# A change to a kernel

A Trainium2 kernel in raw Bass. Each change is traced through the code before it is run; then its result is given, and at the end why.

## The inputs

From the reference program:

~~~python
D_MODEL = 2048
BATCH = 1
SEQ = 512
DEPTH = 1
GRID_W = 64
CTX_LEN = 256
N_MIXERS = 4
NORM_EPS = 1e-6
D_FF = 4 * D_MODEL
N_ADA = 6
FNO_GROUPS = 4
GMLP_CHUNK = 128
GMLP_HEADS = 16
GMLP_WIDTH = D_MODEL
DIFF_HEADS = 8
DIFF_HEAD_DIM = D_MODEL // DIFF_HEADS // 2
DIFF_BLOCK_Q = 128
ROPE_THETA = 10000.0
GLA_HEADS = 4
GLA_DK = D_MODEL // 2
GLA_DV = D_MODEL
GLA_DK_HEAD = GLA_DK // GLA_HEADS
GLA_DV_HEAD = GLA_DV // GLA_HEADS
GLA_GATE_RANK = 16
GLA_TAU = 16.0
GLA_CHUNK = 64
GLA_IN = 2 * GLA_DK + 2 * GLA_DV + 2 * GLA_GATE_RANK
kernel_name = 'hybrid_interleaved_fourier_gmlp_diffattn_gla_dit'
_drawn_inputs = setup_inputs
def setup_inputs(seed: int = 0) -> dict:
    key = jax.random.key(seed)
    keys = iter(jax.random.split(key, 32))
    f32 = jnp.float32
    d = D_MODEL
    def nrm(shape, scale):
        return jax.random.normal(next(keys), shape, f32) * scale
    def gain(shape):
        return 1.0 + 0.05 * jax.random.normal(next(keys), shape, f32)
    n_a, n_b, n_c, n_d = (_layer_count(m) for m in range(N_MIXERS))
    return {
        'x': nrm((BATCH, SEQ, d), 1.0),
        'c': nrm((BATCH, d), 1.0),
        'ctx': nrm((BATCH, CTX_LEN, d), 1.0),
        'c_ctx': nrm((d,), 1.0),
        'w_ada': nrm((DEPTH, d, N_ADA * d), 0.5 * d ** -0.5),
        'b_ada': nrm((DEPTH, N_ADA * d), 0.02),
        'g_norm_mix': gain((DEPTH, d)),
        'g_norm_ffn': gain((DEPTH, d)),
        'w_ffn_in': nrm((DEPTH, d, D_FF), d ** -0.5),
        'w_ffn_out': nrm((DEPTH, D_FF, d), D_FF ** -0.5),
        'g_final': gain((d,)),
        'fno_w_out': nrm((n_a, d, d), d ** -0.5),
        'gmlp_w_in': nrm((n_b, d, 2 * GMLP_WIDTH), d ** -0.5),
        'gmlp_ln_g': gain((n_b, GMLP_WIDTH)),
        'gmlp_ln_b': nrm((n_b, GMLP_WIDTH), 0.02),
        'gmlp_w_s': nrm((n_b, GMLP_HEADS, GMLP_CHUNK, GMLP_CHUNK), GMLP_CHUNK ** -0.5),
        'gmlp_b_s': gain((n_b, GMLP_HEADS, GMLP_CHUNK)),
        'gmlp_w_out': nrm((n_b, GMLP_WIDTH, d), GMLP_WIDTH ** -0.5),
        'diff_w_in': nrm((n_c, d, 3 * d), d ** -0.5),
        'diff_lambda': nrm((n_c, 4, DIFF_HEAD_DIM), 0.1),
        'diff_subln_g': gain((n_c, 2 * DIFF_HEAD_DIM)),
        'diff_w_out': nrm((n_c, d, d), d ** -0.5),
        'gla_w_in': nrm((n_d, d, GLA_IN), d ** -0.5),
        'gla_w_gate_up': nrm((n_d, 2, GLA_GATE_RANK, GLA_DK), GLA_GATE_RANK ** -0.5),
        'gla_b_gate': nrm((n_d, 2, GLA_DK), 0.1),
        'gla_norm_g': gain((n_d, GLA_DV_HEAD)),
        'gla_w_out': nrm((n_d, GLA_DV, d), GLA_DV ** -0.5),
    }
def setup_inputs(seed=0):
    import zlib
    import numpy as np
    out = dict(_drawn_inputs(seed))
    spreads = {}
    factors = {'g_norm_mix': 4.867, 'g_norm_ffn': 3.326}
    for name, (base, spread) in spreads.items():
        noise = np.random.default_rng([zlib.crc32(name.encode()), seed]).standard_normal(out[name].shape)
        drawn = base * np.exp(spread * noise) if base else spread * noise
        out[name] = jnp.asarray(drawn.astype(out[name].dtype))
    for name, factor in factors.items():
        out[name] = (out[name] * factor).astype(out[name].dtype)
    return out
~~~

## The kernel

This version passes the check below. Parts that the changes do not touch are left out, as marked.

~~~python
import math
from contextlib import ExitStack
import numpy as np
import concourse.bass as bass
from concourse import mybir
def fourier_ffn_block(nc, x, c, w_ada, vectors, bias_rows, g_final, w_mix, w_ffn_in, w_ffn_out,
                      seq_table, cos_table, sin_table, identity, out):
    F32, F32R = mybir.dt.float32, mybir.dt.float32r
    ALU, ACT = mybir.AluOpType, mybir.ActivationFunctionType
    P = 128
    N, D = x.shape
    FF = w_ffn_in.shape[1]
    TT = N // P
    DT = D // P
    GROUPS = 4
    GD = D // GROUPS
    GT = GD // P
    FT = 3
    HALF = N // 2
    COLS = 512
    UK = 4
    UNIT = UK * COLS
    DB = D // COLS
    CH = 1024
    CHUNKS = FF // CH
    HT = CH // P
    RAW = 4
    WS = 2
    EPS = 1e-6
    NORM = 1.0 / math.sqrt(N * GD)
    assert N == GD == COLS and D == UNIT
    AHEAD = 5
    SHIFT1, SCALE1, GATE1, SHIFT2, SCALE2, GATE2 = range(6)
# ... lines 34 to 44 left out
    HB = CH // COLS
    up_units = [("up", g, q) for g in range(HB) for q in range(DT // UK)]
# ... lines 47 to 49 left out
    UP_END = [1 + max(j for j, w in enumerate(chunk_units) if w[:2] == ("up", g)) for g in range(HB)]
    DOWN_END = [1 + max(j for j, w in enumerate(chunk_units) if w[:2] == ("down", d)) for d in range(DB)]
    LAST_SCALE = DT - AHEAD
    MODS1 = 5
    MODS_READY = MODS1 + 3
    per_up = DT // len(up_units)
    FIRST_CHUNK = len(units)
# ... lines 57 to 59 left out
    LATER = len(units)
    CU = len(chunk_units)
    assert CU % RAW == 0 and CU % WS == 0 and len(mix_units) % WS == 0
    MU = len(mix_units)
# ... lines 64 to 69 left out
    def unit_at(chunk, j):
        if isinstance(chunk, int) and chunk == 0:
            return position[("c0",) + chunk_units[j]]
        return (chunk - 1) * CU + (LATER + j)
    def slot_of(chunk, j):
        return unit_at(0, j) % RAW if isinstance(chunk, int) and chunk == 0 else (LATER + j) % RAW
    fills = [0] * RAW
# ... lines 77 to 80 left out
    def full_at(chunk, j):
        if isinstance(chunk, int) and chunk == 0:
            return filled[unit_at(0, j)]
        return (chunk - 1) * (16 * CU // RAW) + (fills[(LATER + j) % RAW] + 16 * (j // RAW + 1))
# ... lines 85 to 88 left out
    with ExitStack() as ctx:
        top = [nc.sbuf_base + (-nc.sbuf_base) % 32]
        def region(words):
            at = top[0]
            top[0] += (4 * words + 31) // 32 * 32
            assert top[0] <= nc.sbuf_usable_end
            return at
        def place(name, shape, dt, at, skip=0):
            return nc.alloc_sbuf_tensor_at(name, shape, dt, offset=at + 4 * skip)
        at_x, at_acts, at_hid, at_w = (region(TT * D), region(2 * DT * N), region(2 * HT * N),
                                       region(2 * WS * UNIT))
        at_raw, at_gate, at_acc, at_tmp = region(RAW * UNIT), region(D), region(D), region(D)
        xres = place("xres", [P, TT, D], F32, at_x)
        acts = place("acts", [P, DT, 2, N], F32R, at_acts)
        fo = place("fo", [P, DT, 2, N], F32R, at_acts)
        spec = place("spec", [P, DT, N], F32, at_acts, skip=DT * N)
        hid = place("hid", [P, HT, 2, N], F32R, at_hid)
        seqt = place("seqt", [P, 2, TT, N], F32R, at_hid)
        modp = place("modp", [P, 2, 2, GT, N], F32R, at_hid)
        acc_b = place("acc_b", [P, D], F32, at_hid, skip=2 * HT * N - D)
        normed = place("normed", [P, TT, D], F32, at_hid)
        wsp = place("wsp", [P, WS, 2, UK, COLS], F32R, at_w)
        xsp = place("xsp", [P, 2, 2, TT, GD], F32R, at_w)
        cost = place("cost", [P, 2, GT, 3 * P], F32R, at_w)
        sint = place("sint", [P, 2, GT, 2 * P], F32R, at_gate)
        raw = place("raw", [P, RAW, UNIT], F32, at_raw)
        gate = place("gate", [P, D], F32, at_gate)
        acc_a = place("acc_a", [P, D], F32, at_acc)
        rows = place("rows", [P, 2, COLS], F32, at_acc)
        gfin = place("gfin", [P, D], F32, at_acc)
        gained = place("gained", [P, TT, D], F32, at_acts)
# ... lines 120 to 122 left out
        gated = place("gated", [P, TT, COLS], F32, at_tmp)
# ... lines 124 to 126 left out
        def small(name, shape):
            words = int(np.prod(shape[1:]))
            return place(name, shape, F32, region(words))
        ident = small("ident", [P, P])
# ... lines 131 to 148 left out
        inv = small("inv", [P, 3, TT])
        brow = gate[0:1, :]
        banks = ctx.enter_context(nc.psum_tensor("banks", [P, 8, COLS], F32))
        def sem(name):
            return ctx.enter_context(nc.semaphore(name))
# ... lines 154 to 177 left out
        gain_done = sem("gain_done")
# ... lines 179 to 183 left out
        four_done, four_hi, four_lo = sem("four_done"), sem("four_hi"), sem("four_lo")
        mirrored = sem("mirrored")
        gate_ready = sem("gate_ready")
        w_hi, w_lo, w_used = sem("w_hi"), sem("w_lo"), sem("w_used")
        y_read = sem("y_read")
        x_updated = sem("x_updated")
        norm_done = sem("norm_done")
        h2_turned = sem("h2_turned")
        hmod_done, h2_hi, h2_lo = sem("hmod_done"), sem("h2_hi"), sem("h2_lo")
        h_relu, h_square, h_hi, h_lo = sem("h_relu"), sem("h_square"), sem("h_hi"), sem("h_lo")
        gfin_in = sem("gfin_in")
        y_normed, y_scaled = sem("y_normed"), sem("y_scaled")
        stored = sem("stored")
        HALVES = 2 * HB
        Y1 = DB
        block = ctx.enter_context(nc.Block())
        @block.sync
        def _(sp):
# ... lines 202 to 216 left out
            def consumed(w):
                if w[0] == "ada" and w[1] in (SCALE1, SHIFT1):
                    return gemv_pe, (w[1] == SHIFT1) * DT + w[2] + 1
                if w[0] == "ada":
                    return gemv_step, ada_order.index(w) + 1
                if w in table_order:
                    return table_ready, table_order.index(w) + 1
                return w_lo, weight_order.index(w) + 1
            def load(w, slot, chunk=0):
                src = unit_source(w, chunk)
                dst = raw[:, slot, :]
                if len(src.shape) == 3:
                    dst = dst[:, 0:src.shape[1] * src.shape[2]].rearrange("p (a n) -> p a n", a=src.shape[1])
                sp.dma_start(dst, src).then_inc(raw_full[slot], 16)
            for t in range(TT):
                sp.dma_start(xres[:, t, :], x[t * P:(t + 1) * P, :]).then_inc(x_in[t], 16)
            for u, w in enumerate(units):
                if u >= RAW:
                    sp.wait_ge(*consumed(units[u - RAW]))
                load(w, u % RAW)
            with sp.Fori(1, CHUNKS) as chunk:
                for j, w in enumerate(chunk_units):
                    sp.wait_ge(w_lo, chunk * CU + (MU + j - RAW + 1))
                    load(w, slot_of(chunk, j), chunk)
            for t in range(1, TT, 2):
                sp.wait_ge(y_normed, t // 2 + 1)
                sp.dma_start(out[t * P:(t + 1) * P, :], xres[:, t, :]).then_inc(stored, 16)
        @block.gpsimd
        def _(pool):
            pool.wait_ge(chan_sum, GROUPS * 2)
            pool.dma_start(brow, bias_rows[0:1, :]).then_inc(brow_in, 16)
            pool.wait_ge(x_updated, DB)
            pool.dma_start(brow, bias_rows[1:2, :]).then_inc(brow_in, 16)
            pool.wait_ge(col_sum, 4)
            pool.dma_start(gfin[:, :], g_final.to_broadcast([P, D])).then_inc(gfin_in, 16)
        @block.scalar
        def _(act):
            act.dma_start(ident[:, :], identity).then_inc(const_in, 16)
            act.dma_start(vecs[:, :], vectors).then_inc(const_in, 16)
            act.dma_start(c_rows[:, :], c).then_inc(const_in, 16)
            act.wait_ge(vec_ready, 1)
            nc.scalar.activation(c_exp[:, :], c_t[:, :], ACT.Exp, scale=-1.0).then_inc(exp_done, 1)
            def root(stage):
                act.wait_ge(mean_done, stage + 1)
                nc.scalar.activation(rms[:, stage, :], mean[:, stage, :], ACT.Sqrt).then_inc(rms_done, 1)
            for t in range(TT):
                act.wait_ge(x_in[t], 16)
# ... lines 264 to 269 left out
            def table_high(dst, w):
                u = position[w]
                act.wait_ge(raw_full[u % RAW], filled[u])
                words = dst.shape[1] * dst.shape[2]
                nc.scalar.activation(dst, raw[:, u % RAW, 0:words].rearrange("p (a n) -> p a n", a=dst.shape[1]),
                                     ACT.Copy).then_inc(table_hi, 1)
            def evacuate_spec(d):
                act.wait_ge(spec_sum, d + 1)
                nc.scalar.activation(spec[:, d, :], banks[:, d % 4, :], ACT.Copy).then_inc(spec_done, 1)
                if d == LAST_SCALE:
                    rows_of(0)
            def rows_of(i):
                act.wait_ge(gemv_pe, DT * (i + 1))
                nc.scalar.activation(rows[:, i, :], banks[:, 4 + i, :], ACT.Copy).then_inc(rows_out, 1)
            def spec_high(g):
                act.wait_ge(mod_step, 3)
                if g >= 2:
                    act.wait_ge(chan_sum, 2 * (g - 1))
                for d in range(GT * g, GT * (g + 1)):
                    nc.scalar.activation(modp[:, (g + 1) % 2, 0, d % GT, :], spec[:, d, :], ACT.Copy,
                                         scale=mods[:, SCALE1, d:d + 1]).then_inc(modp_hi, 1)
            for q in range(GROUPS):
                if q >= 2:
                    act.wait_ge(spec_sum, GT * (q - 1))
                for t in range(TT):
                    nc.scalar.activation(xsp[:, q % 2, 0, t, :], xres[:, t, q * GD:(q + 1) * GD], ACT.Copy,
                                         scale=inv[:, 0, t:t + 1]).then_inc(xhi_done, 1)
                if q == 0:
                    table_high(seqt[:, 0, :, :], ("seq",))
# ... lines 299 to 309 left out
            for g in range(GROUPS):
                for h in range(2):
# ... lines 312 to 315 left out
                    if s >= 2:
                        act.wait_ge(four_done, FT * (g - 1) + (1 if h == 0 else FT))
                    nc.scalar.activation(odd[:, h, 1:HALF], banks[:, 2 * h + 1, 1:HALF], ACT.Copy)\
                        .then_inc(odd_done, 1)
# ... lines 320 to 332 left out
            rows_of(1)
            def weight_high(slot, full, ws, used):
                act.wait_ge(raw_full[slot], full)
                if used is not None:
                    act.wait_ge(w_used, used)
                nc.scalar.activation(wsp[:, ws, 0, :, :], raw[:, slot, :].rearrange("p (a n) -> p a n", a=UK),
                                     ACT.Copy).then_inc(w_hi, 1)
            for n, w in enumerate(mix_units):
# ... lines 341 to 346 left out
                if n == 4:
                    act.wait_ge(col_sum, 1)
                    nc.scalar.activation(gate[:, :].rearrange("p (a n) -> p a n", a=DB),
                                         banks[:, 4:8, :], ACT.Copy).then_inc(gate_ready, 1)
            def chunk_high(chunk, j):
                weight_high(slot_of(chunk, j), full_at(chunk, j), (j + 1) % WS, MU + CU * chunk + j - WS + 1)
            def block_squares(stage, d, y):
                act.wait_ge(x_updated, y)
                for t in range(TT):
                    if stage_squares[0] > TT:
                        act.wait_ge(sq_done, stage_squares[0])
                    nc.scalar.activation(block_junk[:, :], xres[:, t, COLS * d:COLS * (d + 1)], ACT.Square,
                                         accum_out=ssq_part[:, t, d:d + 1]).then_inc(sq_done, 1)
                    stage_squares[0] += 1
            stage_squares = [TT]
            chunk_high(0, 0)
            for d in range(DB - 1):
                block_squares(1, d, DB - 1)
            chunk_high(0, 1)
            block_squares(1, DB - 1, DB)
            root(1)
            act.wait_ge(mod_step, MODS_READY)
            for k in range(DT):
                act.wait_ge(h2_turned, k + 1)
                if k >= 2:
                    act.wait_ge(h2_lo, k - 1)
                nc.scalar.activation(hmod[:, k % 2, :], banks[:, 4 + k % 4, :], ACT.Identity,
                                     scale=mods[:, SCALE2, k:k + 1],
                                     bias=mods[:, SHIFT2, k:k + 1]).then_inc(hmod_done, 1)
                act.wait_ge(hmod_done, k + 1)
                nc.scalar.activation(acts[:, k, 0, :], hmod[:, k % 2, :], ACT.Copy).then_inc(h2_hi, 1)
            def hidden_relu(chunk, g, half):
                h = HALVES * chunk + 2 * g + half
                act.wait_ge(w_used, CU * chunk + (MU + UP_END[g]))
                if half == 0 and g == 0:
                    act.wait_ge(x_updated, Y1 + DB * chunk)
                if half == 0:
                    act.wait_ge(h2_lo, DT)
                if not isinstance(h, int) or h >= 1:
                    act.wait_ge(h_square, h)
                b = 4 * (g % 2) + 2 * half
                nc.scalar.activation(relu[:, :, :], banks[:, b:b + 2, :], ACT.Relu).then_inc(h_relu, 1)
            def hidden_high(chunk, g, half):
                h = HALVES * chunk + 2 * g + half
                act.wait_ge(h_square, h + 1)
                t = 4 * g + 2 * half
                nc.scalar.activation(hid[:, t:t + 2, 0, :], square[:, :, :], ACT.Copy).then_inc(h_hi, 1)
            def chunk_body(chunk):
                for j in range(CU):
                    if not (isinstance(chunk, int) and chunk == 0 and j < 2):
                        if j == DT // UK + 1 or j == 2 * (DT // UK) + 1:
                            if j == 2 * (DT // UK) + 1 and isinstance(chunk, int) and chunk == 0:
                                act.wait_ge(col_sum, 4)
                                nc.scalar.activation(gate[:, :].rearrange("p (a n) -> p a n", a=DB),
                                                     banks[:, 0:4, :], ACT.Copy).then_inc(gate_ready, 1)
                            hidden_relu(chunk, j // (DT // UK) - 1, 0)
                        chunk_high(chunk, j)
                        if j == DT // UK + 1 or j == 2 * (DT // UK) + 1:
                            g = j // (DT // UK) - 1
                            hidden_relu(chunk, g, 1)
                            hidden_high(chunk, g, 0)
                            hidden_high(chunk, g, 1)
            chunk_body(0)
            with act.Fori(1, CHUNKS) as chunk:
                chunk_body(chunk)
            for d in range(DB - 1):
                block_squares(2, d, Y1 + DB * CHUNKS - 1)
            block_squares(2, DB - 1, Y1 + DB * CHUNKS)
            root(2)
            act.wait_ge(inv_done, 3)
            act.wait_ge(gain_done, DB)
            for t in range(0, TT, 2):
                nc.scalar.activation(xres[:, t, :], gained[:, t, :], ACT.Copy, scale=inv[:, 2, t:t + 1])\
                    .then_inc(y_scaled, 1)
                act.wait_ge(y_scaled, t // 2 + 1)
                act.dma_start(out[t * P:(t + 1) * P, :], xres[:, t, :]).then_inc(stored, 16)
            act.wait_ge(stored, 16 * TT)
        @block.vector
        def _(dve):
# ... lines 426 to 429 left out
            dve.wait_ge(exp_done, 1)
            nc.vector.tensor_scalar(c_den[:, :], c_exp[:, :], 1.0, None, ALU.add).then_inc(silu_step, 1)
            dve.wait_ge(silu_step, 1)
            nc.vector.reciprocal(c_exp[:, :], c_den[:, :]).then_inc(silu_step, 1)
            dve.wait_ge(silu_step, 2)
            nc.vector.tensor_tensor(silu[:, :], c_t[:, :], c_exp[:, :], ALU.mult).then_inc(silu_step, 1)
            dve.wait_ge(silu_step, 3)
            nc.vector.tensor_copy(silu32[:, :, :], silu[:, :].unsqueeze(2).to_broadcast([P, DT, 32]))\
                .then_inc(silu_ready, 1)
            def inverse(stage):
                dve.wait_ge(sq_done, TT + DB * TT * stage)
                if stage >= 1:
                    nc.vector.tensor_reduce(ssq[:, stage, :], ssq_part[:, :, :], mybir.AxisListType.X, ALU.add)\
                        .then_inc(ssq_sum, 1)
                    dve.wait_ge(ssq_sum, stage)
                nc.vector.tensor_scalar(mean[:, stage, :], ssq[:, stage, :], 1.0 / D, EPS,
                                        ALU.mult, ALU.add).then_inc(mean_done, 1)
                dve.wait_ge(rms_done, stage + 1)
                nc.vector.reciprocal(inv[:, stage, :], rms[:, stage, :]).then_inc(inv_done, 1)
                dve.wait_ge(inv_done, stage + 1)
            steps = [0]
            def gemv(j, k):
                u = position[("ada", j, k)]
                s = u % RAW
                acc = acc_b if j == SHIFT2 else acc_a
                if k == 0:
                    if j == GATE1:
                        dve.wait_ge(rows_turned, 2)
                    elif j == SHIFT2:
                        dve.wait_ge(chan_sum, 2 * GROUPS)
                    else:
                        dve.wait_ge(col_sum, {SCALE2: 1, GATE2: 3}[j])
                dve.wait_ge(raw_full[s], filled[u])
                if k == 0:
                    ins = nc.vector.tensor_scalar(acc[:, :], raw[:, s, :], silu[:, 0:1], None, ALU.mult)
                else:
                    dve.wait_ge(gemv_step, steps[0])
                    ins = nc.vector.scalar_tensor_tensor(acc[:, :], raw[:, s, :], silu[:, k:k + 1], acc[:, :],
                                                         ALU.mult, ALU.add)
                ins.then_inc(gemv_step, 1)
                steps[0] += 1
            def table_low(dst, hi, w, n):
                u = position[w]
                dve.wait_ge(table_hi, n)
                words = dst.shape[1] * dst.shape[2]
                nc.vector.tensor_tensor(dst, raw[:, u % RAW, 0:words].rearrange("p (a n) -> p a n", a=dst.shape[1]),
                                        hi.bitcast(F32), ALU.subtract).then_inc(table_ready, 1)
            def x_low(q):
                for t in range(TT):
                    dve.wait_ge(xhi_done, TT * q + t + 1)
                    nc.vector.scalar_tensor_tensor(
                        xsp[:, q % 2, 1, t, :], xres[:, t, q * GD:(q + 1) * GD], inv[:, 0, t:t + 1],
                        xsp[:, q % 2, 0, t, :].bitcast(F32), ALU.mult, ALU.subtract).then_inc(xlo_done, 1)
            inverse(0)
            x_low(0)
# ... lines 485 to 487 left out
            def add_bias(j, sums):
                nc.vector.tensor_tensor(mods[:, j, :], sums, vec_t[:, j * DT:(j + 1) * DT], ALU.add)\
                    .then_inc(mod_step, 1)
            def times_gain(j, gain):
                nc.vector.scalar_tensor_tensor(mods[:, j, :], mods[:, j, :], 1.0, gain, ALU.add,
                                               ALU.mult).then_inc(mod_step, 1)
            def turned_rows(j, bank):
                dve.wait_ge(vec_ready, 2)
                sums = banks[:, bank, :].rearrange("p (b a r) -> p a b r", b=4, a=4)[:, :, :, 0]
                nc.vector.tensor_tensor(mods[:, j, :].rearrange("p (a b) -> p a b", a=4), sums,
                                        vec_t[:, j * DT:(j + 1) * DT].rearrange("p (a b) -> p a b", a=4),
                                        ALU.add).then_inc(mod_step, 1)
            dve.wait_ge(rows_turned, 1)
            turned_rows(SCALE1, 6)
# ... lines 502 to 508 left out
            def spec_low(g):
                for d in range(GT * g, GT * (g + 1)):
                    dve.wait_ge(modp_hi, d + 1)
                    nc.vector.scalar_tensor_tensor(
                        modp[:, (g + 1) % 2, 1, d % GT, :], spec[:, d, :], mods[:, SCALE1, d:d + 1],
                        modp[:, (g + 1) % 2, 0, d % GT, :].bitcast(F32), ALU.mult, ALU.subtract).then_inc(modp_lo, 1)
            def four_tile(i):
                g, kind = i // FT, i % FT
# ... lines 517 to 550 left out
            nc.vector.tensor_tensor(zero_freq[:, :], fo[:, :, 0, 0].bitcast(F32), fo[:, :, 1, 0].bitcast(F32),
                                    ALU.add).then_inc(zero_step, 1)
            dve.wait_ge(shift_sum, 1)
            for half in range(2):
                dve.wait_ge(zero_step, 1 + half)
                nc.vector.tensor_tensor(zero_freq[:, :], zero_freq[:, :], banks[:, 5, half:2 * DT:2],
                                        ALU.add).then_inc(zero_step, 1)
            dve.wait_ge(zero_step, 3)
            nc.vector.tensor_copy(fo[:, :, 0, 0], zero_freq[:, :]).then_inc(zero_step, 1)
            dve.wait_ge(zero_step, 4)
            nc.vector.tensor_tensor(fo[:, :, 1, 0], zero_freq[:, :], fo[:, :, 0, 0].bitcast(F32),
                                    ALU.subtract).then_inc(zero_step, 1)
            def weight_low(slot, ws, n):
                dve.wait_ge(w_hi, n + 1)
                nc.vector.tensor_tensor(wsp[:, ws, 1, :, :],
                                        raw[:, slot, :].rearrange("p (a n) -> p a n", a=UK),
                                        wsp[:, ws, 0, :, :].bitcast(F32), ALU.subtract).then_inc(w_lo, 1)
            def update_x(y, b, d, gates, done):
                dve.wait_ge(w_used, done)
                dve.wait_ge(gate_ready, gates)
                if not isinstance(y, int) or y >= 1:
                    dve.wait_ge(x_updated, y)
                cols = slice(COLS * d, COLS * (d + 1))
                nc.vector.tensor_tensor(gated[:, :, :], banks[:, b:b + 4, :],
                                        gate[:, cols].unsqueeze(1).to_broadcast([P, TT, COLS]),
                                        ALU.mult).then_inc(y_read, 1)
                dve.wait_ge(y_read, y + 1)
                nc.vector.tensor_tensor(xres[:, :, cols], xres[:, :, cols], gated[:, :, :],
                                        ALU.add).then_inc(x_updated, 1)
            for n, w in enumerate(mix_units):
                u = position[("mix",) + w]
                weight_low(u % RAW, (n + 1) % WS, n)
                for _, j, k in runs[n]:
                    gemv(j, k)
                if n % (DT // UK) == 1 and n > DT // UK:
                    y = n // (DT // UK) - 1
                    update_x(y, 4 * (y % 2), y, 1, (y + 1) * (DT // UK))
            weight_low(slot_of(0, 0), 1, MU)
            weight_low(slot_of(0, 1), 0, MU + 1)
            update_x(DB - 1, 4, DB - 1, 1, MU)
            dve.wait_ge(col_sum, 3)
            add_bias(SHIFT2, banks[:, 0, 0:DT])
            add_bias(SCALE2, banks[:, 0, DT:2 * DT])
            dve.wait_ge(mod_step, MODS_READY - 1)
            times_gain(SCALE2, vec_t[:, 7 * DT:8 * DT])
            dve.wait_ge(x_updated, DB)
            inverse(1)
            for t in range(TT):
                nc.vector.tensor_scalar(normed[:, t, :], xres[:, t, :], inv[:, 1, t:t + 1], None, ALU.mult)\
                    .then_inc(norm_done, 1)
            for k in range(DT):
                dve.wait_ge(h2_hi, k + 1)
                nc.vector.tensor_tensor(acts[:, k, 1, :], hmod[:, k % 2, :], acts[:, k, 0, :].bitcast(F32),
                                        ALU.subtract).then_inc(h2_lo, 1)
            def hidden_square(chunk, g, half):
                h = HALVES * chunk + 2 * g + half
                dve.wait_ge(h_relu, h + 1)
                if not isinstance(h, int) or h >= 1:
                    dve.wait_ge(h_lo, h)
                nc.vector.tensor_tensor(square[:, :, :], relu[:, :, :], relu[:, :, :], ALU.mult)\
                    .then_inc(h_square, 1)
            def hidden_low(chunk, g, half):
                h = HALVES * chunk + 2 * g + half
                dve.wait_ge(h_hi, h + 1)
                t = 4 * g + 2 * half
                nc.vector.tensor_tensor(hid[:, t:t + 2, 1, :], square[:, :, :], hid[:, t:t + 2, 0, :].bitcast(F32),
                                        ALU.subtract).then_inc(h_lo, 1)
            def chunk_body(chunk):
                first = isinstance(chunk, int) and chunk == 0
                for j in range(CU):
                    hidden = j == DT // UK + 1 or j == 2 * (DT // UK) + 1
                    g = j // (DT // UK) - 1
                    if hidden:
                        hidden_square(chunk, g, 0)
                    if not (first and j < 2):
                        weight_low(slot_of(chunk, j), (j + 1) % WS, MU + CU * chunk + j)
                    if hidden:
                        hidden_low(chunk, g, 0)
                        hidden_square(chunk, g, 1)
                        hidden_low(chunk, g, 1)
                    if first and j < len(up_units):
                        for k in range(per_up * j, per_up * (j + 1)):
                            gemv(GATE2, k)
                    if j == 1 and not first:
                        update_x(DB * chunk + (Y1 - 1), 4, DB - 1, 2, CU * chunk + MU)
                    for d in range(DB - 1):
                        if j == DOWN_END[d] + 1:
                            update_x(DB * chunk + (Y1 + d), 4 * (d % 2), d, 2, CU * chunk + (MU + DOWN_END[d]))
            chunk_body(0)
            with dve.Fori(1, CHUNKS) as chunk:
                chunk_body(chunk)
            dve.wait_ge(x_updated, Y1 + DB * CHUNKS - 1)
            dve.wait_ge(gfin_in, 16)
            for d in range(DB):
                cols = slice(COLS * d, COLS * (d + 1))
                nc.vector.tensor_tensor(gained[:, :, cols], xres[:, :, cols],
                                        gfin[:, cols].unsqueeze(1).to_broadcast([P, TT, COLS]),
                                        ALU.mult).then_inc(gain_done, 1)
                if d == DB - 2:
                    update_x(Y1 + DB * CHUNKS - 1, 4, DB - 1, 2, MU + CU * CHUNKS)
                    dve.wait_ge(x_updated, Y1 + DB * CHUNKS)
                elif d == 0:
                    pass
            inverse(2)
            dve.wait_ge(gain_done, DB)
            for t in range(1, TT, 2):
                nc.vector.tensor_scalar(xres[:, t, :], gained[:, t, :], inv[:, 2, t:t + 1], None, ALU.mult)\
                    .then_inc(y_normed, 1)
        @block.tensor
        def _(pe):
            def product(bank, w_hi_ap, w_lo_ap, m_hi, m_lo, first, last):
                nc.tensor.matmul(bank, w_hi_ap, m_hi, start=first, stop=False)
                nc.tensor.matmul(bank, w_hi_ap, m_lo, start=False, stop=False)
                return nc.tensor.matmul(bank, w_lo_ap, m_hi, start=False, stop=last)
            pe.wait_ge(const_in, 48)
            nc.tensor.transpose(banks[:, 0, 0:P], vecs[:, :], ident[:, :])
            nc.tensor.transpose(banks[:, 1, 0:DT], c_rows[:, :], ident[0:DT, 0:DT]).then_inc(turned, 1)
            pe.wait_ge(vec_ready, 2)
            def gemv_rows(i, k):
                u = position[("ada", (SCALE1, SHIFT1)[i], k)]
                pe.wait_ge(raw_full[u % RAW], filled[u])
                for a in range(4):
                    mm = nc.tensor.matmul(banks[32 * a:32 * (a + 1), 4 + i, :], silu32[:, k, :],
                                          raw[:, u % RAW, COLS * a:COLS * (a + 1)], start=(k == 0),
                                          stop=(k == DT - 1))
                mm.then_inc(gemv_pe, 1)
            def turn_rows(i, bank):
                pe.wait_ge(rows_out, i + 1)
                for b in range(4):
                    mm = nc.tensor.transpose(banks[:, bank, P * b:P * (b + 1)], rows[:, i, P * b:P * (b + 1)],
                                             ident[:, :])
                mm.then_inc(rows_turned, 1)
            pe.wait_ge(silu_ready, 1)
            vectors_left = [(0, k) for k in range(DT)] + [(1, k) for k in range(DT)]
# ... lines 685 to 687 left out
            for d in range(DT):
# ... lines 689 to 693 left out
                for t in range(TT):
                    mm = product(banks[:, d % 4, :], xsp[:, q % 2, 0, t, cols], xsp[:, q % 2, 1, t, cols],
                                 seqt[:, 0, t, :], seqt[:, 1, t, :], t == 0, t == TT - 1)
                mm.then_inc(spec_sum, 1)
                gemv_rows(*vectors_left.pop(0))
                if d == LAST_SCALE + 2:
                    turn_rows(0, 6)
            def column_sums(acc, bank, col):
                for d in range(DT):
                    mm = nc.tensor.matmul(banks[:, bank, col + d:col + d + 1], acc[:, P * d:P * (d + 1)],
                                          ones[:, 0:1], start=(d == 0 and col == 0), stop=True, skip_group_check=True)
                mm.then_inc(col_sum, 1)
            def row_sums(acc, bank, rows):
                pe.wait_ge(brow_in, 16 * rows)
                for d in range(DB):
                    cols = slice(COLS * d, COLS * (d + 1))
                    nc.tensor.matmul(banks[:, bank + d, :], ones[0:1, :], brow[0:1, cols], start=True, stop=False)
                    mm = nc.tensor.matmul(banks[:, bank + d, :], ones[:, :], acc[:, cols], start=False, stop=True)
                mm.then_inc(col_sum, 1)
            pe.wait_ge(table_ready, 3)
            pe.wait_ge(spec_done, DT)
            for g in range(GROUPS):
                pe.wait_ge(modp_lo, GT * (g + 1))
                for h in range(2):
                    if g >= 1:
                        pe.wait_ge(four_done, FT * (g - 1) + (1 if h == 0 else FT))
                    if g == 0 and h == 1:
                        pe.wait_ge(mod_step, 1)
# ... lines 722 to 728 left out
                    for d in range(GT):
                        mm = product(banks[:, 2 * h + 1, 0:HALF], sint[:, 0, d, cols], sint[:, 1, d, cols],
                                     modp[:, (g + 1) % 2, 0, d, HALF:], modp[:, (g + 1) % 2, 1, d, HALF:],
                                     d == 0, d == GT - 1)
                    mm.then_inc(chan_sum, 1)
                    for _ in range(2):
                        if vectors_left:
# ... lines 736 to 739 left out
            for i in range(DT):
                kind = (0, 1, 0, 2)[i % GT]
                cols = slice(P * kind, P * (kind + 1))
                for d in range(GT):
                    at = GT * (i // GT) + d
                    nc.tensor.matmul(banks[:, 5, 2 * i:2 * i + 2], cost[:, 0, d, cols], shifts[:, at, :],
                                     start=(d == 0), stop=False)
                    mm = nc.tensor.matmul(banks[:, 5, 2 * i:2 * i + 2], cost[:, 1, d, cols], shifts[:, at, :],
                                          start=False, stop=(d == GT - 1))
            mm.then_inc(shift_sum, 1)
            pe.wait_ge(ones_set, 1)
            def token_unit(b, ws, n, left, q, k_tiles):
                pe.wait_ge(w_lo, n + 1)
                for kk in range(UK):
                    k = UK * q + kk
                    for t in range(TT):
                        tok = slice(P * t, P * (t + 1))
                        mm = product(banks[:, b + t, :], left[:, k, 0, tok], left[:, k, 1, tok],
                                     wsp[:, ws, 0, kk, :], wsp[:, ws, 1, kk, :], k == 0, k == k_tiles - 1)
                mm.then_inc(w_used, 1)
            pe.wait_ge(zero_step, 5)
            for n, (d, q) in enumerate(mix_units):
                if q == 0:
                    if d == 1:
                        pe.wait_ge(gate_ready, 1)
                    if d >= 2:
                        pe.wait_ge(y_read, d - 1)
                token_unit(4 * (d % 2), (n + 1) % WS, n, fo, q, DT)
                if n == 3:
                    pe.wait_ge(gemv_step, DT)
                    row_sums(acc_a, 4, 1)
            pe.wait_ge(y_read, DB - 1)
            pe.wait_ge(gemv_step, 2 * DT)
            column_sums(acc_b, 0, 0)
            pe.wait_ge(gemv_step, 3 * DT)
            column_sums(acc_a, 0, DT)
            pe.wait_ge(norm_done, TT)
            for k in range(DT):
                if k >= 4:
                    pe.wait_ge(hmod_done, k - 3)
                for t in range(TT):
                    mm = nc.tensor.transpose(banks[:, 4 + k % 4, P * t:P * (t + 1)],
                                             normed[:, t, P * k:P * (k + 1)], ident[:, :])
                mm.then_inc(h2_turned, 1)
            def chunk_body(chunk):
                first = isinstance(chunk, int) and chunk == 0
                for j, (what, a, q) in enumerate(chunk_units):
                    n = MU + CU * chunk + j
                    b = 4 * (a % 2)
                    if what == "up":
                        if q == 0:
                            pe.wait_ge(y_read, Y1 + DB * chunk - 1 + a)
                            if first and a == 0:
                                pe.wait_ge(mod_step, MODS_READY)
                        pe.wait_ge(w_lo, n + 1)
                        for kk in range(UK):
                            k = UK * q + kk
                            if first and a == 0:
                                pe.wait_ge(h2_lo, k + 1)
                            for f in range(4):
                                cols = slice(P * f, P * (f + 1))
                                mm = product(banks[:, b + f, :], wsp[:, (j + 1) % WS, 0, kk, cols],
                                             wsp[:, (j + 1) % WS, 1, kk, cols], acts[:, k, 0, :], acts[:, k, 1, :],
                                             k == 0, k == DT - 1)
                        mm.then_inc(w_used, 1)
                        if first and j == len(up_units) - 1:
                            pe.wait_ge(h_relu, 2)
                            pe.wait_ge(gemv_step, 4 * DT)
                            row_sums(acc_a, 0, 2)
                            pe.wait_ge(gate_ready, 2)
                    else:
                        if q == 0:
                            if a < 2:
                                pe.wait_ge(h_relu, HALVES * chunk + 2 * (a + 1))
                            else:
                                pe.wait_ge(y_read, Y1 + DB * chunk + a - 1)
                        pe.wait_ge(h_lo, HALVES * chunk + 2 * (q + 1))
                        token_unit(b, (j + 1) % WS, n, hid, q, HT)
            chunk_body(0)
            with pe.Fori(1, CHUNKS) as chunk:
                chunk_body(chunk)
INPUTS = ("x", "c", "w_ada", "vectors", "bias_rows", "g_final", "w_mix", "w_ffn_in", "w_ffn_out",
          "seq_table", "cos_table", "sin_table", "identity")
def fourier_tables(n):
    a = np.arange(n)
    angle = 2 * np.pi * (np.outer(a, a) % n) / n
    cos, sin = np.cos(angle), np.sin(angle)
    half = n // 2
    seq = np.concatenate([cos[:, :half + 1], sin[:, 1:half]], axis=1)
    kept = np.concatenate([cos[:, 1:half + 1], cos[:, half // 2 + 1:half], cos[:, :1]], axis=1)
    return [t.astype(np.float32) for t in (seq, kept, sin[:, 1:half + 1])]
def mirrored_rows(w, groups):
    size = w.shape[0] // groups
    half = size // 2
    order = np.r_[1:half + 1, size - 1:half:-1, 0]
    return w.reshape(groups, size, -1)[:, order].reshape(w.shape)
def kernel(**inputs):
# ... lines 837 to 852 left out
    aps = [nc.dram_tensor(k, v.shape, mybir.dt.from_np(v.dtype), kind="ExternalInput").ap()
           for k, v in data.items()]
    out = nc.dram_tensor("out", (n, d), mybir.dt.float32, kind="ExternalOutput").ap()
# ... lines 856 to 859 left out
~~~

## The check

Each version is built for the chip and then run in the instruction-level simulator with its race detector on. The run must end, and the outputs must be finite and agree with the reference within bounds. A version can fail by a data race, a semaphore race, a deadlock, NaN or inf, wrong values, a read of memory that it has not written, or a refusal by the build. The simulator fills memory that was never written with NaN and refuses most reads of bytes that still belong to an earlier tile.

## Change 1, to the kernel above

~~~diff
--- before.py
+++ after.py
@@ -106,7 +106,7 @@
         seqt = place("seqt", [P, 2, TT, N], F32R, at_hid)
         modp = place("modp", [P, 2, 2, GT, N], F32R, at_hid)
         acc_b = place("acc_b", [P, D], F32, at_hid, skip=2 * HT * N - D)
-        normed = place("normed", [P, TT, D], F32, at_hid)
+        diag = place("diag", [P, TT, P], F32, at_hid)
         wsp = place("wsp", [P, WS, 2, UK, COLS], F32R, at_w)
         xsp = place("xsp", [P, 2, 2, TT, GD], F32R, at_w)
         cost = place("cost", [P, 2, GT, 3 * P], F32R, at_w)
@@ -187,7 +187,10 @@
         w_hi, w_lo, w_used = sem("w_hi"), sem("w_lo"), sem("w_used")
         y_read = sem("y_read")
         x_updated = sem("x_updated")
-        norm_done = sem("norm_done")
+        tile_sum = sem("tile_sum")
+        tile_gated = sem("tile_gated")
+        tile_updated = sem("tile_updated")
+        diag_ready = sem("diag_ready")
         h2_turned = sem("h2_turned")
         hmod_done, h2_hi, h2_lo = sem("hmod_done"), sem("h2_hi"), sem("h2_lo")
         h_relu, h_square, h_hi, h_lo = sem("h_relu"), sem("h_square"), sem("h_hi"), sem("h_lo")
@@ -351,8 +354,13 @@
             def chunk_high(chunk, j):
                 weight_high(slot_of(chunk, j), full_at(chunk, j), (j + 1) % WS, MU + CU * chunk + j - WS + 1)
             def block_squares(stage, d, y):
-                act.wait_ge(x_updated, y)
+                if d < DB - 1:
+                    act.wait_ge(x_updated, y)
                 for t in range(TT):
+                    if d == DB - 1 and t < TT - 1:
+                        act.wait_ge(tile_updated, (TT - 1) * (stage - 1) + t + 1)
+                    elif d == DB - 1:
+                        act.wait_ge(x_updated, y)
                     if stage_squares[0] > TT:
                         act.wait_ge(sq_done, stage_squares[0])
                     nc.scalar.activation(block_junk[:, :], xres[:, t, COLS * d:COLS * (d + 1)], ACT.Square,
@@ -362,11 +370,12 @@
             chunk_high(0, 0)
             for d in range(DB - 1):
                 block_squares(1, d, DB - 1)
-            chunk_high(0, 1)
             block_squares(1, DB - 1, DB)
             root(1)
             act.wait_ge(mod_step, MODS_READY)
             for k in range(DT):
+                if k == 2:
+                    chunk_high(0, 1)
                 act.wait_ge(h2_turned, k + 1)
                 if k >= 2:
                     act.wait_ge(h2_lo, k - 1)
@@ -414,7 +423,7 @@
             block_squares(2, DB - 1, Y1 + DB * CHUNKS)
             root(2)
             act.wait_ge(inv_done, 3)
-            act.wait_ge(gain_done, DB)
+            act.wait_ge(gain_done, DB - 1 + TT)
             for t in range(0, TT, 2):
                 nc.scalar.activation(xres[:, t, :], gained[:, t, :], ACT.Copy, scale=inv[:, 2, t:t + 1])\
                     .then_inc(y_scaled, 1)
@@ -577,6 +586,27 @@
                 dve.wait_ge(y_read, y + 1)
                 nc.vector.tensor_tensor(xres[:, :, cols], xres[:, :, cols], gated[:, :, :],
                                         ALU.add).then_inc(x_updated, 1)
+            def update_tiles(i, y, gates, done, after=None):
+                d = DB - 1
+                cols = slice(COLS * d, COLS * (d + 1))
+                dve.wait_ge(gate_ready, gates)
+                dve.wait_ge(x_updated, y)
+                for t in range(TT):
+                    last = t == TT - 1
+                    if last:
+                        dve.wait_ge(w_used, done)
+                    else:
+                        dve.wait_ge(tile_sum, (TT - 1) * i + t + 1)
+                    nc.vector.tensor_tensor(gated[:, t, :], banks[:, 4 + t, :], gate[:, cols], ALU.mult)\
+                        .then_inc(y_read if last else tile_gated, 1)
+                    if last:
+                        dve.wait_ge(y_read, y + 1)
+                    else:
+                        dve.wait_ge(tile_gated, (TT - 1) * i + t + 1)
+                    nc.vector.tensor_tensor(xres[:, t, cols], xres[:, t, cols], gated[:, t, :], ALU.add)\
+                        .then_inc(x_updated if last else tile_updated, 1)
+                    if after is not None:
+                        after(t)
             for n, w in enumerate(mix_units):
                 u = position[("mix",) + w]
                 weight_low(u % RAW, (n + 1) % WS, n)
@@ -586,19 +616,19 @@
                     y = n // (DT // UK) - 1
                     update_x(y, 4 * (y % 2), y, 1, (y + 1) * (DT // UK))
             weight_low(slot_of(0, 0), 1, MU)
-            weight_low(slot_of(0, 1), 0, MU + 1)
-            update_x(DB - 1, 4, DB - 1, 1, MU)
+            update_tiles(0, DB - 1, 1, MU)
+            inverse(1)
+            nc.vector.tensor_tensor(diag[:, :, :], ident[:, :].unsqueeze(1).to_broadcast([P, TT, P]),
+                                    inv[:, 1, :].unsqueeze(2).to_broadcast([P, TT, P]), ALU.mult)\
+                .then_inc(diag_ready, 1)
             dve.wait_ge(col_sum, 3)
             add_bias(SHIFT2, banks[:, 0, 0:DT])
             add_bias(SCALE2, banks[:, 0, DT:2 * DT])
             dve.wait_ge(mod_step, MODS_READY - 1)
             times_gain(SCALE2, vec_t[:, 7 * DT:8 * DT])
-            dve.wait_ge(x_updated, DB)
-            inverse(1)
-            for t in range(TT):
-                nc.vector.tensor_scalar(normed[:, t, :], xres[:, t, :], inv[:, 1, t:t + 1], None, ALU.mult)\
-                    .then_inc(norm_done, 1)
             for k in range(DT):
+                if k == 2:
+                    weight_low(slot_of(0, 1), 0, MU + 1)
                 dve.wait_ge(h2_hi, k + 1)
                 nc.vector.tensor_tensor(acts[:, k, 1, :], hmod[:, k % 2, :], acts[:, k, 0, :].bitcast(F32),
                                         ALU.subtract).then_inc(h2_lo, 1)
@@ -641,18 +671,19 @@
                 chunk_body(chunk)
             dve.wait_ge(x_updated, Y1 + DB * CHUNKS - 1)
             dve.wait_ge(gfin_in, 16)
-            for d in range(DB):
+            for d in range(DB - 1):
                 cols = slice(COLS * d, COLS * (d + 1))
                 nc.vector.tensor_tensor(gained[:, :, cols], xres[:, :, cols],
                                         gfin[:, cols].unsqueeze(1).to_broadcast([P, TT, COLS]),
                                         ALU.mult).then_inc(gain_done, 1)
-                if d == DB - 2:
-                    update_x(Y1 + DB * CHUNKS - 1, 4, DB - 1, 2, MU + CU * CHUNKS)
-                    dve.wait_ge(x_updated, Y1 + DB * CHUNKS)
-                elif d == 0:
-                    pass
+            def gain_last(t):
+                cols = slice(COLS * (DB - 1), D)
+                dve.wait_ge(x_updated if t == TT - 1 else tile_updated, Y1 + DB * CHUNKS if t == TT - 1 else TT + t)
+                nc.vector.tensor_tensor(gained[:, t, cols], xres[:, t, cols], gfin[:, cols], ALU.mult)\
+                    .then_inc(gain_done, 1)
+            update_tiles(1, Y1 + DB * CHUNKS - 1, 2, MU + CU * CHUNKS, gain_last)
             inverse(2)
-            dve.wait_ge(gain_done, DB)
+            dve.wait_ge(gain_done, DB - 1 + TT)
             for t in range(1, TT, 2):
                 nc.vector.tensor_scalar(xres[:, t, :], gained[:, t, :], inv[:, 2, t:t + 1], None, ALU.mult)\
                     .then_inc(y_normed, 1)
@@ -748,14 +779,16 @@
                                           start=False, stop=(d == GT - 1))
             mm.then_inc(shift_sum, 1)
             pe.wait_ge(ones_set, 1)
-            def token_unit(b, ws, n, left, q, k_tiles):
+            def token_unit(b, ws, n, left, q, k_tiles, by_tile=False):
                 pe.wait_ge(w_lo, n + 1)
-                for kk in range(UK):
-                    k = UK * q + kk
-                    for t in range(TT):
-                        tok = slice(P * t, P * (t + 1))
+                for t in range(TT):
+                    tok = slice(P * t, P * (t + 1))
+                    for kk in range(UK):
+                        k = UK * q + kk
                         mm = product(banks[:, b + t, :], left[:, k, 0, tok], left[:, k, 1, tok],
                                      wsp[:, ws, 0, kk, :], wsp[:, ws, 1, kk, :], k == 0, k == k_tiles - 1)
+                    if by_tile and t < TT - 1:
+                        mm.then_inc(tile_sum, 1)
                 mm.then_inc(w_used, 1)
             pe.wait_ge(zero_step, 5)
             for n, (d, q) in enumerate(mix_units):
@@ -764,7 +797,7 @@
                         pe.wait_ge(gate_ready, 1)
                     if d >= 2:
                         pe.wait_ge(y_read, d - 1)
-                token_unit(4 * (d % 2), (n + 1) % WS, n, fo, q, DT)
+                token_unit(4 * (d % 2), (n + 1) % WS, n, fo, q, DT, by_tile=n == MU - 1)
                 if n == 3:
                     pe.wait_ge(gemv_step, DT)
                     row_sums(acc_a, 4, 1)
@@ -773,14 +806,18 @@
             column_sums(acc_b, 0, 0)
             pe.wait_ge(gemv_step, 3 * DT)
             column_sums(acc_a, 0, DT)
-            pe.wait_ge(norm_done, TT)
-            for k in range(DT):
+            def turn_tokens(k):
                 if k >= 4:
                     pe.wait_ge(hmod_done, k - 3)
                 for t in range(TT):
-                    mm = nc.tensor.transpose(banks[:, 4 + k % 4, P * t:P * (t + 1)],
-                                             normed[:, t, P * k:P * (k + 1)], ident[:, :])
+                    mm = nc.tensor.matmul(banks[:, 4 + k % 4, P * t:P * (t + 1)],
+                                          xres[:, t, P * k:P * (k + 1)], diag[:, t, :], start=(t == 0), stop=True,
+                                          skip_group_check=True)
                 mm.then_inc(h2_turned, 1)
+            LEAD = 3
+            pe.wait_ge(diag_ready, 1)
+            for k in range(LEAD):
+                turn_tokens(k)
             def chunk_body(chunk):
                 first = isinstance(chunk, int) and chunk == 0
                 for j, (what, a, q) in enumerate(chunk_units):
@@ -795,6 +832,8 @@
                         for kk in range(UK):
                             k = UK * q + kk
                             if first and a == 0:
+                                if k + LEAD < DT:
+                                    turn_tokens(k + LEAD)
                                 pe.wait_ge(h2_lo, k + 1)
                             for f in range(4):
                                 cols = slice(P * f, P * (f + 1))
@@ -814,7 +853,7 @@
                             else:
                                 pe.wait_ge(y_read, Y1 + DB * chunk + a - 1)
                         pe.wait_ge(h_lo, HALVES * chunk + 2 * (q + 1))
-                        token_unit(b, (j + 1) % WS, n, hid, q, HT)
+                        token_unit(b, (j + 1) % WS, n, hid, q, HT, by_tile=j == CU - 1)
             chunk_body(0)
             with pe.Fori(1, CHUNKS) as chunk:
                 chunk_body(chunk)
~~~

### Trace

1. The hunks in order:
 - Allocation: `normed` gives way to `diag` [P, TT, P] F32 at `at_hid`.
 - Semaphores: `norm_done` goes; `tile_sum`, `tile_gated`, `tile_updated` and `diag_ready` arrive.
 - `block_squares`: for d = 3 the waits become `tile_updated` for t = 0..2 and `x_updated` for t = 3.
 - ACT: `chunk_high(0, 1)` moves to k == 2 of the h2 loop; the final gain wait becomes DB-1+TT = 7.
 - DVE: new `update_tiles` (banks 4..7, `gated`, `xres`).
 - DVE middle: `weight_low` of unit (0,1) moves to k == 2, `diag` is built, the `normed` loop goes.
 - DVE tail: `gain_last` per tile, then `update_tiles(1, ...)`.
 - PE: `token_unit` runs t outside kk and increments `tile_sum` when `by_tile`.
 - PE: `turn_tokens` multiplies `xres` by `diag`, three tiles ahead and then interleaved with the first up block (banks 4..7).
 - PE chunk body: `by_tile=j == CU - 1`.

2. Sizes: TT = 4, DT = 16, DB = 4, CHUNKS = 8, HB = 2, HT = 8. The up units number 2·4 = 8 and the down units 4·2 = 8, so CU = 16 and MU = 16. The order of `chunk_units` is in an omitted line. However, `update_x(DB * chunk + (Y1 - 1), 4, DB - 1, 2, CU * chunk + MU)` takes column block 3 as complete only when the whole preceding chunk is complete, and the other blocks are updated at `DOWN_END[d] + 1` within the chunk. Block 3 is therefore last, in banks 4..7.

3. `diag` fills 512 words at the start of `at_hid`; `acc_b` starts at word 6144 of it, so the two do not meet. Could `seqt` or `modp` still be in use there? DVE writes `diag` after `update_tiles(0, DB - 1, 1, MU)`, whose last tile waits `w_used` for MU, and PE's earlier reads of the tables precede that. The later `hid` write waits on `h_square`, then `h_relu`, then `dve`-independent `act.wait_ge(w_used, CU * chunk + (MU + UP_END[g]))`, by which point PE has read `diag`. The overlay is ordered. DVE reads `ident` and `inv`, the latter after `inverse(1)` ends on its `inv_done` wait.

4. Is `turn_tokens` legal and numerically sound? Both operands are F32 in SBUF, and the output is 128 columns of one bank. `start=(t == 0)` clears the bank's bits; tiles 1..3 then write disjoint columns whose bits are clear and overwrite. The Trainium skill's PSUM page describes that idiom: the first flag is used once per bank, with later groups in disjoint columns. `diag` scales token t by its `inv`, which replaces `normed`. Banks 4..7 are free because `diag_ready` follows every read by `update_tiles(0)`. Reuse from k = 4 waits `hmod_done` k-3. The up block with a = 0 uses banks 0..3. Sound.

5. Does the moved unit (0,1) deadlock? PE issues turns 0, 1, 2 after `diag_ready`. ACT at k = 2 runs `chunk_high(0, 1)`, waiting `w_used` MU+0+1-2+1 = 16, which the mix phase has met. DVE at k = 2 waits `w_hi` 18. PE needs `w_lo` 18 only at up unit 1, when k = 4 starts. Unit 0 needs `w_lo` 17, given earlier. At k = 0 PE issues turn 3 and waits `h2_lo` 1; at k = 12 it issues turn 15; from 13 it issues none. Turn 4 waits `hmod_done` 1. No cycle.

6. Is anything lost with the moved DVE work? The chain is `update_tiles(0)`, `tile_updated` 1..3 and `x_updated` 4, then ACT's squares, `sq_done` 20, `inverse(1)`, `rms_done` 2. ACT runs `root(1)` before waiting on `mod_step`, so DVE can reach `add_bias`. Bank 0 holds the column sums; PE waits `mod_step` 8 before its up unit writes bank 0. Closed by `pe.wait_ge(mod_step, MODS_READY)`.

7. First use of `update_tiles`, i = 0. PE calls `by_tile=n == MU - 1` at n = 15. The bank 4 result increments `tile_sum` to 1, bank 5 to 2, bank 6 to 3; `w_used` 16 covers bank 7. DVE waits for 1, 2, 3. TensorE matmuls complete in program order, so each count means that bank is finished while PE writes the next. Correct.

8. Second use, i = 1: DVE's line is `dve.wait_ge(tile_sum, (TT - 1) * i + t + 1)`, giving 4, 5, 6. How many increments occur before the last chunk? `token_unit(b, (j + 1) % WS, n, hid, q, HT, by_tile=j == CU - 1)` stands in `chunk_body`, which runs once for chunk 0 and again under `pe.Fori(1, CHUNKS)` for chunks 1..7. The condition names no chunk. Values after the last unit:
 - mix: 3
 - chunk 0: 6
 - chunk 1: 9
 - chunk 4: 18
 - chunk 6: 24
 - chunk 7: 27

 The increments for chunk 7 are 25, 26 and 27. The waits for 4, 5, 6 have been met since the end of chunk 0.

9. Does another wait order those reads? Before `update_tiles(1)`, DVE waits `x_updated` 35 and `gate_ready` 2. The 35th update is d = 2 of chunk 7, whose `update_x` waits `w_used` 16+112+14 = 142. That covers units 0..13 of the chunk. DVE's `weight_low` for j = 15 waits on ACT's `w_hi`, and `chunk_high` waits `w_used` MU+112+15-1 = 142, the same bound. Nothing covers units 14 and 15, which are the two d = 3 units accumulating in banks 4..7.

10. Is PE held back from those units until DVE is done? Unit 14 waits `y_read` Y1+28+3-1 = 34, which is the read of d = 1, and its `w_lo`; unit 15 waits its own `w_lo`. Both have what they need without any act of `update_tiles(1)`. So PE may write banks 4, 5 and 6 while DVE executes `nc.vector.tensor_tensor(gated[:, t, :], banks[:, 4 + t, :], gate[:, cols], ALU.mult)` for t = 0..2. Only t = 3 waits `w_used` 144. The three `gained` operations in between add time and no ordering.

11. Remaining counts. `tile_gated` and `tile_updated` are incremented only inside `update_tiles`, three per call, so their waits of 4..6 for i = 1 are right. ACT's stage 2 squares wait `tile_updated` 3·1+t+1 = 4..6, matching. `gain_last` waits TT+t = 4, 5, 6, also matching. `gain_done` totals 3+4 = 7. The inner updates at j == 1 in the loop use the old whole-block wait and are sound. `tile_sum` waits have increments from PE alone, so no other engine can satisfy them; the fault is in the memory order.

12. Forecast: the build and the earlier phases hold. At the tail the waits on `tile_sum` for 4..6 are stale against a final 27, leaving DVE reads of PSUM banks 4..6 unordered with PE's last accumulations. The lack of order is certain on every schedule, and a partial sum read is its consequence when timing lets it. The race detector should report this data race, ahead of any wrong value.

Verdict before the run: it fails with a data race (chance of passing: 4 in 100).

### Result

The version deadlocked.

~~~text
DeadlockException: Deadlock detected!
simulate(): machine quiescent with 10 timeline(s) still parked — deadlock:
  Core 0: PE waits for DVE, DVE waits for ACT, ACT waits for PE.
  The program has branches, so an instruction said to be still to come may never run.
  Core 0: PE is stuck at I-3635 (EventSemaphore, just before kernel.py:813): w_lo (Sem148) is 18 and must be >= 19. DVE I-1584 (TensorTensor, kernel.py:574) would add 1, but comes 13 instructions after I-1562, where DVE is stuck; 29 more instructions would add to it.
  Core 0: DVE is stuck at I-1562 (TensorTensor, kernel.py:633): h2_hi (Sem158) is 11 and must be >= 12. ACT I-828 (Activation, kernel.py:386) would add 1, but comes 2 instructions after I-825, where ACT is stuck; 4 more instructions would add to it.
  Core 0: ACT is stuck at I-825 (EventSemaphore, just before kernel.py:382): h2_turned (Sem156) is 11 and must be >= 12. PE I-3639 (Matmult, kernel.py:813) would add 1, but comes 4 instructions after I-3635, where PE is stuck; 4 more instructions would add to it.
  Core 0: PL is stuck at I-511 (DMACopy, kernel.py:254): col_sum (Sem126) is 3 and must be >= 4. PE I-3972 (Matmult, kernel.py:742) would add 1, but comes 319 instructions a
~~~

## Trying a fix

PE waits `w_lo` 19: MU 16, up unit j = 2. After units 0 and 1, `k + LEAD` has reached only 10, so `h2_turned` is 11. ACT needs 12 at k = 11 and DVE needs `h2_hi` 12. Turn 11 follows PE's wait, while ACT and DVE prepare units 2 and 3 only after their h2 loops. Interleaving `turn_tokens` set this off; step 5 stopped at unit 1. The message is cut in Pool's line. A repair on PE alone must issue turns 11 to 15 before unit 2's wait. Preparing the weights earlier would likely also need the GATE2 `gemv` calls moved, since all share the `raw` ring. The tail fault of steps 8 to 10 stands: seven looped chunks move the last three counts of `tile_sum` to 25 to 27.

~~~diff
--- before.py
+++ after.py
@@ -597,5 +597,5 @@
                         dve.wait_ge(w_used, done)
                     else:
-                        dve.wait_ge(tile_sum, (TT - 1) * i + t + 1)
+                        dve.wait_ge(tile_sum, (TT - 1) * CHUNKS * i + t + 1)
                     nc.vector.tensor_tensor(gated[:, t, :], banks[:, 4 + t, :], gate[:, cols], ALU.mult)\
                         .then_inc(y_read if last else tile_gated, 1)
@@ -829,9 +829,12 @@
                             if first and a == 0:
                                 pe.wait_ge(mod_step, MODS_READY)
+                        if first and a == 0 and q == 2:
+                            for k in range(UK * q + LEAD, DT):
+                                turn_tokens(k)
                         pe.wait_ge(w_lo, n + 1)
                         for kk in range(UK):
                             k = UK * q + kk
                             if first and a == 0:
-                                if k + LEAD < DT:
+                                if q < 2:
                                     turn_tokens(k + LEAD)
                                 pe.wait_ge(h2_lo, k + 1)
~~~

Turns 11 to 15 wait `hmod_done` 8 to 12, which ACT and DVE reach without weights of units 2 or 3. Both h2 loops then end and supply `w_lo` 19 and 20. Each turn is still issued once. The tail waits become 25, 26 and 27, while the first use keeps 1 to 3. Overlays in left-out lines remain the main risk, because squares and tile updates now overlap, but similar overlap existed before. Chance of passing: 88 in 100.

The patched version passed the check.

The run confirms that the two hunks together pass the check; the patched version was not run on a chip. It does not prove the `tile_sum` hunk alone, since no run reached the tail without it. The patch cures the cycle. It gives up the interleaving of turns 11 to 15 with units 2 and 3, whose halves still come after both h2 loops. The other place to mend is those loops, likely with the GATE2 `gemv` calls moved along; the order of the loads in the `raw` ring is in left-out lines.

## Why change 1 failed

Each engine runs its stream in order, so an increment that stands after a loop cannot serve a wait on which that loop's remaining trips depend. That it applies here comes from the code's semaphore counts. Before the change PE issued all sixteen groups of transposes ahead of `chunk_body`, so both h2 loops could finish first. A chip would hang too: the Trainium skill's page on debugging hangs names unsatisfiable semaphore waits as a cause.

The trace in hindsight. Step 5 went wrong. It tested units 0 and 1, said "PE needs `w_lo` 18 only at up unit 1", jumped to k = 12 and closed with "No cycle". It assumed that the later units of the a = 0 block had their halves ready. The printed condition `if not (isinstance(chunk, int) and chunk == 0 and j < 2):` in ACT, and `if not (first and j < 2):` in DVE, put units 2 and 3 behind all sixteen h2 trips. Running k = 8 by hand would have shown it.

Step 12's "the earlier phases hold" falls with it, and so does the race as first failure, since the tail is never reached. The `tile_sum` miscount in steps 8 to 10 holds on the code, but no run showed its race. The patched version does not have it: `(TT - 1) * CHUNKS * i + t + 1` gives waits that only the last chunk meets.

To carry over. When one engine's producing loop is interleaved with a consuming loop that has its own waits, step through every unit boundary and check that each awaited increment does not stand after a loop which needs the producer's remaining trips.
